# A change to a kernel

A Trainium2 kernel in Tile. Each change is traced through the code before it is run; then its result is given, and at the end why.

## The inputs

From the reference program:

~~~python
D_MODEL = 1024
BATCH = 1
SEQ = 2048
DEPTH = 1
DEC_BATCH = 1
DEC_SEQ = 64
PAST_LEN = 128
CHUNK = 64
Q_BLOCK = 128
A_HEADS = 4
A_QK_DIM = 64
A_V_DIM = 2 * A_QK_DIM
B_HEADS = 8
B_DIM = 64
A_WIDTH = A_HEADS * A_V_DIM
B_WIDTH = B_HEADS * B_DIM
MIX_WIDTH = A_WIDTH + B_WIDTH
ROT_DIM = A_QK_DIM // 4
ROPE_THETA = 500000.0
EPS = 1e-6
A_QK_WIDTH = A_HEADS * 2 * A_QK_DIM
IN_WIDTH = 2 * A_QK_WIDTH + 2 * A_WIDTH + 4 * B_WIDTH + B_HEADS
FORGET_BIAS = 3.0
kernel_name = "hybrid_diff_fox_stream_step"
F32 = jnp.float32
_first_inputs = setup_inputs
~~~

The reference program's inputs, by name, type and shape:

~~~text
x_prompt: float32 [1, 2048, 1024]
x_sample: float32 [1, 64, 1024]
cache_a_k: float32 [1, 1, 128, 4, 2, 64]
cache_a_v: float32 [1, 1, 128, 4, 128]
cache_b_k: float32 [1, 1, 128, 8, 64]
cache_b_v: float32 [1, 1, 128, 8, 64]
cache_b_logf: float32 [1, 1, 128, 8]
c_prompt: float32 [1, 1024]
c_sample: float32 [1, 1024]
norm_g: float32 [1, 1024]
w_ada: float32 [1, 1024, 3072]
b_ada: float32 [1, 3072]
w_in: float32 [1, 1024, 4104]
b_f: float32 [1, 8]
qn_a: float32 [1, 64]
kn_a: float32 [1, 64]
lam_q1: float32 [1, 64]
lam_k1: float32 [1, 64]
lam_q2: float32 [1, 64]
lam_k2: float32 [1, 64]
subln_g: float32 [1, 128]
qn_b: float32 [1, 64]
kn_b: float32 [1, 64]
w_out: float32 [1, 1024, 1024]
~~~

## The kernel

This version passes the check below. Parts that the changes do not touch are left out, as marked.

~~~python
from contextlib import ExitStack
import numpy as np
import concourse.bass as bass
import concourse.bass_isa as bass_isa
import concourse.tile as tile
from concourse import mybir
from concourse._compat import with_exitstack
F32 = mybir.dt.float32
F16 = mybir.dt.float16
BF16 = mybir.dt.bfloat16
I32 = mybir.dt.int32
AF = mybir.ActivationFunctionType
ALU = mybir.AluOpType
AX = mybir.AxisListType.X
PSUM = bass.MemoryType.PSUM
DRAM = bass.MemoryType.DRAM
D = 1024
KC = 8
# ... lines 19 to 26 left out
class Plan:
# ... lines 28 to 39 left out
    class Op:
        __slots__ = ("eng", "calls", "pos", "dur", "acc", "tiles", "preds", "succs", "npred", "rt", "start", "end", "idx", "hw", "prio", "first", "kind", "new", "dma", "block")
    class Eng:
        def __init__(self, plan, name, real):
            self._p, self._n, self._r = plan, name, real
# ... lines 45 to 48 left out
    def __init__(self, nc):
        self.ops, self.pos, self.tiles = [], -1e6, {}
        self.tags = {}
        self.pe, self.act, self.dve, self.pool, self.sp = (
            Plan.Eng(self, n, e) for n, e in zip(Plan.ENGINES, (nc.tensor, nc.scalar, nc.vector, nc.gpsimd, nc.sync)))
        self._mask = {}
        self.fresh, self.first, self.name = True, False, "start"
# ... lines 56 to 61 left out
        self.tiles[t.tensor.name] = info
        return t
    def event(self, pos, first=False, name="start"):
        self.pos, self.fresh, self.first, self.name = pos, True, first, name
    def access(self, ap):
# ... lines 67 to 69 left out
        if info["space"] == bass.MemoryType.DRAM:
            key = (tuple(ap.ap), ap.offset, "d")
            m = self._mask.get(key)
            if m is None:
                offs = [ap.offset]
                for st_, c in list(ap.ap)[:-1]:
                    offs = [o + st_ * i for o in offs for i in (range(c) if st_ else (0,))]
                st_, c = list(ap.ap)[-1]
# ... lines 78 to 86 left out
        dims = list(ap.ap)
        key = (tuple(dims), ap.offset, size)
        got = self._mask.get(key)
        if got is None:
            pst, pn = dims[0]
            p0, off = divmod(ap.offset, pst)
# ... lines 93 to 120 left out
    def record(self, eng, fn, method, a, kw):
# ... lines 122 to 140 left out
        else:
            o = Plan.Op()
            o.eng, o.calls, o.pos, o.dur, o.acc, o.idx, o.hw = eng, [], self.pos, 0.0, [], len(ops), 0.0
            o.first, o.kind = self.first, self.name + " " + eng + " d" * ("dma" in method)
# ... lines 145 to 149 left out
            o.hw, o.dur = dur
            o.block = "transpose" in method
        else:
            o.dur += dur
        o.acc += acc
    @staticmethod
    def run(ap):
        n = 1
        for s, c in reversed(list(ap.ap)[0 if bass.MemoryType.DRAM in str(ap.space) else 1:]):
            if s != n:
                break
            n *= c
        return n
    @staticmethod
    def count(ap):
        n = 1
        for _, c in list(ap.ap)[1:]:
            n *= c
        return n
    def cost(self, eng, method, a, kw, aw, ar):
# ... lines 170 to 176 stand in the diff
                return 625.0, 112.0 * n / 128 * list(ar[0].ap)[0][1] / 128
            ap, out = list(aw[0].ap), aw[0]
            src = ar[0]
            tot = 1
            for _, c in ap:
                tot *= c
            size = 4 if "32" in str(out.dtype) else 2
            row = size * min(self.run(x) for x in (out, src))
            return 450.0, tot * size / 360.0 * max(1.0, 512.0 / max(row, 64))
        if eng == "ACT":
            x = sum(93 for k in ("scale", "bias", "accum_out") if self.is_ap(kw.get(k)))
            if "Ln" in str(kw["func"]):
                x += 2560
            return 0.833 * n + (50 if psum(ar[0]) else 93) + x
        sc = sum(1 for k in ("scalar", "scalar1", "scalar2", "scale") if self.is_ap(kw.get(k)))
        if eng == "DVE":
            f32 = all("32" in str(x.dtype) and not psum(x) for x in aw[:1] + ar[:1])
            if method in ("tensor_scalar", "tensor_copy") and f32 and "accum_out" not in kw:
                return 66 + 0.521 * n + 62 * sc
# ... lines 196 to 207 left out
    def link(self):
        for o in self.ops:
# ... lines 210 to 223 left out
            for t in o.tiles:
                if t["seq"] is None:
                    seq = self.tags[t["tag"]][1]
                    t["seq"], t["first"] = len(seq), o
# ... lines 228 to 344 left out
    def prioritize(self, actual=False):
        t, at = 0.0, []
# ... lines 347 to 353 left out
        for (space, tag), (bufs, tiles) in self.tags.items():
            for a, b in zip(tiles, tiles[bufs:]):
                reuse[id(a)] = b["first"]
        for o in reversed(self.ops):
            if o.eng != "PE":
# ... lines 359 to 366 left out
                o.prio = -1e9 if o.first else d + self.SHIFT.get(o.kind, 0.0)
# ... lines 368 to 372 left out
def hybrid_layer_kernel(ctx: ExitStack, tc: tile.TileContext, x_prompt, x_sample, cache_a_k, cache_a_v,
# ... lines 374 to 378 left out
    plan = Plan(nc)
    pe, act, dve, pool, sp = plan.pe, plan.act, plan.dve, plan.pool, plan.sp
# ... lines 381 to 396 left out
    sb = ctx.enter_context(tc.tile_pool(name="sb", bufs=1))
    ps = ctx.enter_context(tc.tile_pool(name="ps", bufs=1, space=PSUM))
    dr = ctx.enter_context(tc.tile_pool(name="dr", bufs=1, space=DRAM))
    def st(shape, dt, name, tag=None, bufs=None):
        return plan.tile(sb, "SB", shape, dt, name, tag or name, bufs or 1)
    def S_tile(name):
        return plan.tile(ps, bass.MemoryType.PSUM, [128, 1024], F32, name, "S", 2)
    def Q_tile(name):
        return plan.tile(ps, bass.MemoryType.PSUM, [128, 512], F32, name, "qkv", 3)
    def O_tile(name):
        return plan.tile(ps, bass.MemoryType.PSUM, [128, 512], F32, name, "po", 1)
    hT_d = [plan.tile(dr, bass.MemoryType.DRAM, [128, 16, 256], F16, f"hTd{j}", f"hTd{j}", 1) for j in range(NB)]
    og_d = [plan.tile(dr, bass.MemoryType.DRAM, [256 if j < NB else TS, D], F32, f"ogd{j}", f"ogd{j}", 1) for j in range(NSL)]
    mod_d = plan.tile(dr, bass.MemoryType.DRAM, [2, 2, D], F32, "mod_d", "mod_d", 1)
    gate_d = plan.tile(dr, bass.MemoryType.DRAM, [2, D], F32, "gate_d", "gate_d", 1)
    nck_d = plan.tile(dr, bass.MemoryType.DRAM, [8, T], F32, "nck_d", "nck_d", 1)
    ncks_d = plan.tile(dr, bass.MemoryType.DRAM, [8, PAST + TS], F32, "ncks_d", "ncks_d", 1)
    def sigma(bound, name, tag=None, bufs=1, floor=True):
# ... lines 415 to 419 left out
        dve.tensor_scalar(out=s[:, 0:1], in0=e, scalar1=-1, scalar2=268 << 23, op0=ALU.mult, op1=ALU.add)
        dve.tensor_scalar(out=s[:, 1:2], in0=e, scalar1=14 << 23, scalar2=None, op0=ALU.subtract)
        return s.bitcast(F32)
    ring = [st([128, 2, WW], F16, f"wc{i}") for i in range(17)]
    free = list(range(17))
# ... lines 425 to 428 left out
    def w_load(g, k):
# ... lines 430 to 432 left out
        rows = w_in[k * 128:(k + 1) * 128, :]
        if g < 4:
            sp.dma_start(out=t[:, WF:WW].rearrange("p (s c) -> p s c", s=4),
                         in_=rows[:, 0:2048].rearrange("p (s c) -> p s c", s=4)[:, :, g * 128:(g + 1) * 128])
        else:
            p = g - 4
            sp.dma_start(out=t[:, WF:WF + 384].rearrange("p (s c) -> p s c", s=3),
                         in_=rows[:, 2048:3584].rearrange("p (s c) -> p s c", s=3)[:, :, p * 128:(p + 1) * 128])
            sp.dma_start(out=t[:, WF + 384:WW], in_=rows[:, 3592 + p * 128:3592 + (p + 1) * 128])
    f_box = []
    def f_load():
        f_box.append(st([128, KC, WF], F32, "fcols", tag="rt", bufs=1))
        sp.dma_start(out=f_box[0], in_=w_in[:, 3584:3592].rearrange("(k p) f -> p k f", p=128))
    def f_copy():
        for k in range(KC):
# ... lines 448 to 451 left out
    def w_max(g, k):
        if k == 0:
            wmx[g] = st([128, KC], F32, f"wmx{g}", tag="wmx", bufs=2)
        dve.tensor_reduce(out=wmx[g][:, k:k + 1], in_=rawv(g, k), axis=AX, op=ALU.max, apply_absolute_value=True)
    def w_sigma(g):
        m = st([128, 2], F32, f"wm1_{g}", tag="wm1", bufs=2)
        dve.tensor_reduce(out=m[:, 0:1], in_=wmx[g], axis=AX, op=ALU.max)
# ... lines 459 to 465 left out
    def w_unscale(g):
        u, s = usc[g], wsig[g]
        dve.tensor_scalar(out=u[:, 1:2], in0=s[:, 1:2], scalar1=sig_h[:, 1:2], scalar2=None, op0=ALU.mult)
        dve.tensor_scalar(out=u[:, 2:3], in0=u[:, 1:2], scalar1=0.5, scalar2=None, op0=ALU.mult)
        dve.tensor_scalar(out=u[:, 3:4], in0=s[:, 0:1], scalar1=sig_h[:, 0:1], scalar2=float(2.0 ** -25),
                          op0=ALU.mult, op1=ALU.mult)
    def w_coef(g):
        u = usc[g]
        if g < 4:
# ... lines 475 to 478 left out
            pool.tensor_scalar(out=sgw[g], in0=subg, scalar1=u[:, 5:6], scalar2=0.0, op0=ALU.mult, op1=ALU.add)
# ... lines 480 to 482 left out
    def w_split(g, k):
# ... lines 484 to 488 left out
        if g == 0:
            act.activation(out=hi, in_=src, func=AF.Copy, scale=usc[g][:, 0:1])
            dve.scalar_tensor_tensor(out=lo, in0=src, scalar=usc[g][:, 0:1], in1=hi, op0=ALU.mult, op1=ALU.subtract)
        else:
            pool.tensor_scalar(out=src, in0=src, scalar1=usc[g][:, 0:1], scalar2=0.0, op0=ALU.mult, op1=ALU.add)
            act.activation(out=hi, in_=src, func=AF.Copy)
            pool.tensor_tensor(out=lo, in0=src, in1=hi, op=ALU.subtract)
        free.append(raw.pop((g, k)))
    def w_free(g):
        for k in range(KC):
            free.append(next(i for i in range(17) if ring[i] is wsp[g, k]))
            del wsp[g, k]
    plan.event(-100, True)
    for k in range(W_FIRST):
        w_load(0, k)
    cc = st([128, 2, KC], F32, "cc")
    sp.dma_start(out=cc[:, 0, :], in_=c_prompt[0].rearrange("(p k) -> p k", k=KC))
    sp.dma_start(out=cc[:, 1, :], in_=c_sample[0].rearrange("(p k) -> p k", k=KC))
    wada_v = w_ada.rearrange("(p k) n -> p k n", k=KC)
    ADA_TAGS = (("PB", 2),) * 2 + (("E", 3),) * 3 + (("PT", 3),) * 3
    ada_w = {}
    def load_ada(n):
        tag, bufs = ADA_TAGS[n]
        hf, k = n // 4, 2 * (n % 4)
        t = ada_w[n] = st([128, 2, 2, 512], F32, f"wada{n}", tag=tag, bufs=bufs)
        for i in range(2):
            sp.dma_start(out=t[:, i], in_=wada_v[:, k + i, 0:2 * D].rearrange("p (s c) -> p s c", s=2)[:, :, hf * 512:hf * 512 + 512])
    bada = st([1, 2 * D], F32, "bada", tag="hT", bufs=2)
    sp.dma_start(out=bada, in_=b_ada[0:1, 0:2 * D])
    ident = st([128, 128], F32, "ident")
# ... lines 519 to 521 left out
    ones = st([1, 8], F32, "ones")
    dve.memset(ones, 1.0)
# ... lines 524 to 529 left out
    grow = st([128, 512], F32, "grow", tag="qd", bufs=1)
    cst = st([128, 3 * 128], F32, "cst", tag="u", bufs=2)
    sp.dma_start(out=cst, in_=consts[:, 0:384])
    for hf in range(2):
        sp.dma_start(out=grow[64 * hf + 32:64 * hf + 34, :], in_=norm_g[0:1, hf * 512:hf * 512 + 512].partition_broadcast(2))
    dve.tensor_copy(ident, cst[:, 0:128])
# ... lines 536 to 541 left out
        sp.dma_start(out=subg, in_=subln_g[0:1, :].partition_broadcast(128))
        sp.dma_start(out=bf_b, in_=b_f[0:1, :].partition_broadcast(128))
        dve.tensor_copy(mask_b16, cst[:, 128:384].rearrange("p (a b) -> p a b", a=2))
        dve.tensor_copy(maskS, cst[0:64, 256:320])
    cth = st([128, 2, KC], F32, "cth")
    cs = st([128, KC, 2], F32, "cs")
    act.activation(out=cth, in_=cc, func=AF.Tanh, scale=0.5)
    dve.scalar_tensor_tensor(out=cth, in0=cth, scalar=1.0, in1=cc, op0=ALU.add, op1=ALU.mult)
    dve.tensor_scalar(out=cs.rearrange("p k i -> p i k"), in0=cth, scalar1=0.5, scalar2=None, op0=ALU.mult)
# ... lines 551 to 557 left out
    def make_coefs():
        sqk = {}
        for i in range(4):
            b = st([128, 1], F32, f"gb{i}")
            dve.tensor_reduce(out=b, in_=g4[:, i, :], axis=AX, op=ALU.max, apply_absolute_value=True)
            dve.tensor_scalar(out=b, in0=b, scalar1=12.0, scalar2=None, op0=ALU.mult)
            sqk[i] = sigma(b, f"sg{i}")
        for b in range(2):
            sq, sk = sqk[2 * b], sqk[2 * b + 1]
            gt = st([128, 4, 64], F32, f"gain{b}")
            dve.tensor_scalar(out=gt[:, 0:2, :], in0=g4[:, 2 * b:2 * b + 1, :].broadcast_to([128, 2, 64]),
                              scalar1=sq[:, 0:1], scalar2=None, op0=ALU.mult)
            dve.tensor_copy(gt[:, 2:4, :], g4[:, 2 * b + 1:2 * b + 2, :].broadcast_to([128, 2, 64]))
            gain[b] = gt
            cf = st([128, 4], F32, f"cf{b}")
            dve.tensor_scalar(out=cf[:, 1:2], in0=sq[:, 1:2], scalar1=-0.125, scalar2=None, op0=ALU.mult)
            dve.tensor_scalar(out=cf[:, 0:1], in0=cf[:, 1:2], scalar1=sk[:, 1:2], scalar2=None, op0=ALU.mult)
            dve.tensor_scalar(out=cf[:, 3:4], in0=sq[:, 0:1], scalar1=-8.0, scalar2=None, op0=ALU.mult)
            dve.tensor_scalar(out=cf[:, 2:3], in0=cf[:, 3:4], scalar1=sk[:, 0:1], scalar2=None, op0=ALU.mult)
            nalpha[b], nalphaS[b], ninva[b], ninvaS[b] = cf[:, 0:1], cf[:, 1:2], cf[:, 2:3], cf[:, 3:4]
            sigk[b] = sk[:, 0:1]
        for i in range(2):
            dve.tensor_tensor_reduce(out=lt, in0=lamv[:, 2 * i, :], in1=lamv[:, 2 * i + 1, :], scale=1.0, scalar=0.0,
                                     op0=ALU.mult, op1=ALU.add, accum_out=lam[:, i:i + 1])
        act.activation(out=lam[:, 0:2], in_=lam[:, 0:2], func=AF.Exp)
        dve.tensor_scalar(out=lam[:, 2:3], in0=lam[:, 0:1], scalar1=lam[:, 1:2], scalar2=float(LAM_INIT),
                          op0=ALU.subtract, op1=ALU.add)
        dve.memset(lams[:, 0:1], 1.0)
        dve.tensor_scalar(out=lams[:, 1:2], in0=lam[:, 2:3], scalar1=-1.0, scalar2=None, op0=ALU.mult)
        dve.tensor_tensor(out=lam[:, 3:4], in0=lam[:, 2:3], in1=lams[:, 1:2], op=ALU.max)
        dve.tensor_scalar(out=lam[:, 3:4], in0=lam[:, 3:4], scalar1=1.0, scalar2=1.0 / P14, op0=ALU.add, op1=ALU.mult)
        dve.reciprocal(out=lam[:, 4:5], in_=ilamc)
        dve.tensor_scalar(out=lamc, in0=lams, scalar1=lam[:, 4:5], scalar2=None, op0=ALU.mult)
        dve.tensor_scalar(out=subg, in0=subg, scalar1=float(1.0 - LAM_INIT), scalar2=None, op0=ALU.mult)
        dve.tensor_scalar(out=subgS, in0=subg[0:64], scalar1=0.5, scalar2=None, op0=ALU.mult)
    mod_ps = {}
    WARM0, WARM1 = 9, 10
    modr = st([128, 512], F32, "modr", tag="sq", bufs=1)
    gsP = st([128, D], F32, "gsP", tag="nk", bufs=5)
    gsS = st([64, D], F32, "gsS", tag="nk", bufs=5)
# ... lines 598 to 625 stand in the diff
            sp.dma_start(out=mod_d[:, s, hf * 512:hf * 512 + 512], in_=modr[c:c + 2, :])
    def mod_load(i):
        for s in range(2):
            t = ((shP, gsP), (shS, gsS))[i][s]
            sp.dma_start(out=t, in_=mod_d[i:i + 1, s, :].partition_broadcast(128 - 64 * i))
    def warm(n):
        for _ in range(n):
            pe.matmul(mod_ps["w"], ident_b, ident_b.unsqueeze(1).broadcast_to([128, 4, 128]), start=True, stop=True)
    def gate_load(k):
        if k == 0:
            mod_ps["b"] = st([1, D], F32, "badag", tag="xh", bufs=2)
            sp.dma_start(out=mod_ps["b"], in_=b_ada[0:1, 2 * D:3 * D])
        ada_w["g", k] = st([128, D], F32, f"wadag{k}", tag="nk", bufs=5)
        sp.dma_start(out=ada_w["g", k], in_=wada_v[:, k, 2 * D:3 * D])
    def gate_mm(k):
        if k == 0:
            mod_ps["g"] = Q_tile("gatep")
        for c in range(4):
            p, cols = mod_ps["g"][32 * c:32 * c + 2, 0:256], slice(c * 256, c * 256 + 256)
            pe.matmul(p, cs[:, k, :], ada_w["g", k][:, cols], start=(k == 0), stop=False)
            if k == KC - 1:
                pe.matmul(p, ones[0:1, 0:2], mod_ps["b"][0:1, cols], start=False, stop=True)
    def gate_out():
        r = st([128, 256], F32, "gaterow", tag="skq", bufs=1)
        for c in range(4):
            a = slice(32 * c, 32 * c + 2)
            act.activation(out=r[a, :], in_=mod_ps["g"][a, 0:256], func=AF.Copy)
            sp.dma_start(out=gate_d[:, c * 256:c * 256 + 256], in_=r[a, :])
    x_t, hT = {}, {}
    XE = 1
    hTs = st([128, 16, 64], F16, "hTs")
    def x_load(j, t):
        P = 128 if j < NB else TS
        if 0 < j <= XE:
            if t == 0:
                x_t[j] = st([128, 2, D], F32, f"x{j}", tag="E", bufs=3)
            x_t[j, t] = x_t[j][:, t, :]
        else:
            x_t[j, t] = st([128, D], F32, f"x{j}_{t}", tag="xh", bufs=2)
        src = xp[(2 * j + t) * 128:(2 * j + t + 1) * 128, :] if j < NB else xs
        sp.dma_start(out=x_t[j, t][0:P, :], in_=src)
    hrs, hhl = {}, {}
    def h_stat(j, t):
        P = 128 if j < NB else TS
        junk = st([128, D], F32, f"junk{j}_{t}", tag="nk", bufs=5)
        r = st([128, 2], F32, f"hr{j}_{t}", tag="hr", bufs=4)
        x = x_t[j, t][0:P, :]
        act.activation(out=junk[0:P, :], in_=x, func=AF.Square, accum_out=r[0:P, 0:1])
# ... lines 674 to 696 stand in the diff
        gs, sh = (gsP, shP) if j < NB else (gsS, shS)
        dve.scalar_tensor_tensor(out=x, in0=x, scalar=hrs[j, t][0:P, 1:2], in1=gs[0:P, :], op0=ALU.mult, op1=ALU.mult)
        dve.tensor_tensor(out=x, in0=x, in1=sh[0:P, :], op=ALU.add)
    def h_split(j, t):
        P = 128 if j < NB else TS
        x = x_t[j, t][0:P, :].rearrange("p (k c) -> p k c", c=128)
        hl = st([128, KC, 2, 128], F16, f"hl{j}_{t}", tag="PB", bufs=2)
        act.activation(out=hl[0:P, :, 0, :], in_=x, func=AF.Copy, scale=sig_h[0:P, 0:1])
        dve.scalar_tensor_tensor(out=hl[0:P, :, 1, :], in0=x, scalar=sig_h[0:P, 0:1], in1=hl[0:P, :, 0, :], op0=ALU.mult, op1=ALU.subtract)
        hhl[j, t] = hl
    def h_trans(j, t):
        if j < NB:
            if t == 0:
                hT[0, j] = st([128, 16, 256], F16, f"hT0_{j}", tag="hT", bufs=2)
            sp.dma_start_transpose(out=hT[0, j][:, :, t * 128:(t + 1) * 128],
                                   in_=hhl.pop((j, t)).rearrange("p k a b -> p (k a b)"))
            if t == 1:
                h_store(j)
        else:
            sp.dma_start_transpose(out=hTs, in_=hhl.pop((j, t))[0:TS].rearrange("p k a b -> p (k a b)"))
    def h_store(j):
        for a in range(0, 16, 8):
            sp.dma_start(out=hT_d[j][:, a:a + 8, :], in_=hT[0, j][:, a:a + 8, :])
    def h_load(g, j):
        hT[g, j] = st([128, 16, 256], F16, f"hT{g}_{j}", tag="hT", bufs=2)
        sp.dma_start(out=hT[g, j], in_=hT_d[j])
# ... lines 723 to 729 stand in the diff
    for n in range(8):
        load_ada(n)
        if n in (3, 5):
            x_load(0, (n - 3) // 2)
    plan.event(-100, name="first w")
    f_copy()
    for k in range(KC):
        w_max(0, k)
    w_sigma(0)
    for k in range(KC):
        w_split(0, k)
# ... lines 741 to 746 stand in the diff
            mod_mm(hf, k)
            if 8 * hf + k >= WARM0:
                plan.event(-95.5 + 8 * hf + k)
# ... lines 750 to 757 stand in the diff
        warm(3)
    plan.event(-79, name="second x")
    mod_load(0)
    for j in range(1, XE + 1):
        for t in range(2):
# ... lines 763 to 778 stand in the diff
    ropeP = st([128, NT, 2, 16], F32, "ropeP")
    sp.dma_start(out=ropeP, in_=rope.rearrange("(t p) a b -> p t a b", p=128))
    ropeS = st([64, 1, 2, 16], F32, "ropeS")
    sp.dma_start(out=ropeS, in_=rope[PAST:PAST + TS].unsqueeze(1))
    load_small()
    make_coefs()
    w_coef(0)
    mod_load(1)
    lf = st([128, NT + 1, 8], F32, "lf")
    dve.memset(lf[:, NT, :], 0.0)
    qk_ps, z_ps, g1_t, u_t, n_t = {}, {}, {}, {}, {}
    qT, KT, VT, qd_t, kd_t, rs_t = {}, {}, {}, {}, {}, {}
    def inp(g, j, t, k0, k1):
        if k0 == 0:
            qk_ps[g, j, t] = Q_tile(f"q{g}_{j}_{t}")
            if g == 0 and j == 0 and t == 0:
                qk_ps["f"] = Q_tile("qf")
        p = qk_ps[g, j, t]
        for k in range(k0, k1):
            w = wsp[g, k]
            hi, lo = w[:, 0, WF:WW], w[:, 1, WF:WW]
            if j < NB:
                h, c = hT[g, j], slice(t * 128, t * 128 + 128)
# ... lines 802 to 804 left out
                if g == 0:
                    pe.matmul(f_cols(2 * j + t), h0, w[:, :, 0:WF], start=(k == 0), stop=False)
                    pe.matmul(f_cols(2 * j + t)[:, 0, :], h1, w[:, 0, 0:WF], start=False, stop=(k == KC - 1))
                pe.matmul(p, h1, hi, start=False, stop=(k == KC - 1))
            else:
                h = hTs[:, 2 * k:2 * k + 2, :].rearrange("p a b -> p (a b)")
                pe.matmul(p, h, hi, start=(k == 0), stop=(k == KC - 1))
# ... lines 812 to 814 left out
                if g == 0:
                    pe.matmul(f_cols(2 * j), h, w[:, :, 0:WF], start=(k == 0), stop=(k == KC - 1))
    def f_cols(i):
        return qk_ps["f"][:, i * 2 * WF:(i + 1) * 2 * WF].rearrange("p (a f) -> p a f", f=WF)
    def f_evac():
        s = usc[0]
        p = qk_ps["f"][:, 0:NT * 2 * WF].rearrange("p (t a f) -> p t a f", a=2, f=WF)
        act.activation(out=lf[:, 0:NT, :], in_=p[:, :, 1, :], func=AF.Copy, scale=s[:, 1:2])
        dve.scalar_tensor_tensor(out=lf[:, 0:NT, :], in0=p[:, :, 0, :], scalar=s[:, 1:2], in1=lf[:, 0:NT, :], op0=ALU.mult, op1=ALU.add)
        p = f_cols(NT)
        m = st([64, 3, WF], F32, "lowf")
        act.activation(out=m[:, 0:2, :], in_=p[64:128], func=AF.Copy, scale=s[64:128, 1:2])
        act.activation(out=m[:, 2, :], in_=p[0:64, 1, :], func=AF.Copy, scale=s[0:64, 1:2])
        dve.scalar_tensor_tensor(out=lf[0:64, NT, :], in0=p[0:64, 0, :], scalar=s[0:64, 1:2], in1=m[:, 0, :], op0=ALU.mult, op1=ALU.add)
        for i in (1, 2):
            dve.tensor_tensor(out=lf[0:64, NT, :], in0=lf[0:64, NT, :], in1=m[:, i, :], op=ALU.add)
    def u_tile(g, j):
        return st([128, 2, 384], F32, f"u{g}_{j}", tag="xh" if (g > 1 or g == 1 and j >= 6) and j % 2 else "u", bufs=2)
    def q_evac(g, j, t):
# ... lines 834 to 836 left out
        act.activation(out=u[:, t, :], in_=qk_ps[g, j, t][:, 0:384], func=AF.Copy, scale=s)
    def z_post(g, j, t):
# ... lines 839 to 842 left out
        act.activation(out=w, in_=z, func=AF.Tanh, scale=usc[g][:, 2:3])
        dve.scalar_tensor_tensor(out=w, in0=w, scalar=1.0, in1=z, op0=ALU.add, op1=ALU.mult)
        qk_ps.pop((g, j, t))
        if t == 1 and g < 4:
            pool.tensor_tensor(out=g1_t[g, j], in0=g1_t[g, j], in1=sgw[g].unsqueeze(1).broadcast_to([128, 2, 128]), op=ALU.mult)
    def q_evac_s(g):
        u = u_t[g, NB] = u_tile(g, NB)
        m = st([64, 512], F32, f"lowr{g}", tag="sq", bufs=1)
        p, s = qk_ps.pop((g, NB, 0)), usc[g]
        act.activation(out=m, in_=p[64:128, :], func=AF.Copy, scale=s[64:128, 1:2])
        for t, a, b in ((0, 0, 384), (1, 384, 512)):
            dve.scalar_tensor_tensor(out=u[0:64, t, 0:b - a], in0=p[0:64, a:b], scalar=s[0:64, 1:2], in1=m[:, a:b], op0=ALU.mult, op1=ALU.add)
    def z_post_s(g):
# ... lines 856 to 858 left out
        act.activation(out=w, in_=z, func=AF.Tanh, scale=0.5)
        dve.scalar_tensor_tensor(out=w, in0=w, scalar=1.0, in1=z, op0=ALU.add, op1=ALU.mult)
# ... lines 861 to 864 left out
    def out_rows(ap, g, j):
        c = slice((g % 4) * 128, (g % 4) * 128 + 128)
# ... lines 867 to 869 left out
    def ep_square(g, j):
        P, nt = dims(j)
        u = u_t[g, j]
        sp.dma_start(out=out_rows(ovs[g // 4, int(j == NB)], g, j), in_=u[0:P, 0:nt, 256:384])
        sq = st([128, 2, 256], F32, f"sq{g}_{j}", tag="sq", bufs=1)
        act.activation(out=sq[0:P, 0:nt, :], in_=u[0:P, 0:nt, 0:256], func=AF.Square)
        r = rs_t[g, j] = st([128, 8], F32, f"rs{g}_{j}", tag="rs", bufs=2)
        dve.tensor_reduce(out=r[0:P, 0:4 * nt], in_=sq[0:P, 0:nt, :].rearrange("p t (a d) -> p (t a) d", d=64), axis=AX, op=ALU.add)
    def ep_rstd(g, j):
# ... lines 879 to 881 left out
        pool.tensor_scalar(out=rr, in0=rr, scalar1=1.0 / 64, scalar2=EPS, op0=ALU.mult, op1=ALU.add)
        pool.tensor_tensor(out=rr, in0=rr, in1=mhalf[0:P, 0:4 * nt], op=ALU.pow)
    def ep_v(g, j):
        u = u_t[g, j]
        hf, b0 = (2 * j) // 8, (2 * j) % 8
        if b0 == 0:
            VT[g, hf] = st([128, 8, 2, 128], F16, f"VT{g}_{hf}", tag="VT", bufs=3)
        v = VT[g, hf]
        sv = usc[g][:, 3:4]
        if g < 4:
            src = u[:, :, 256:384]
            hi, lo = v[:, b0:b0 + 2, 0, :], v[:, b0:b0 + 2, 1, :]
            act.activation(out=hi, in_=src, func=AF.Copy, scale=sv)
            dve.scalar_tensor_tensor(out=lo, in0=src, scalar=sv, in1=hi, op0=ALU.mult, op1=ALU.subtract)
        else:
            for s in range(2):
                src = u[:, :, 256 + s * 64:256 + (s + 1) * 64]
                hi, lo = v[:, b0:b0 + 2, s, 0:64], v[:, b0:b0 + 2, s, 64:128]
                act.activation(out=hi, in_=src, func=AF.Copy, scale=sv)
                dve.scalar_tensor_tensor(out=lo, in0=src, scalar=sv, in1=hi, op0=ALU.mult, op1=ALU.subtract)
    def ep_apply(g, j):
# ... lines 903 to 906 left out
        rb = r[0:P, 0:4 * nt].rearrange("p (t a) -> p t a", t=nt).unsqueeze(3).broadcast_to([P, nt, 4, 64])
        dve.tensor_tensor(out=n, in0=n, in1=rb, op=ALU.mult)
    def ep_gain(g, j):
# ... lines 910 to 912 left out
        gb = gain[g // 4][0:P].rearrange("p a d -> p (a d)").unsqueeze(1).broadcast_to([P, nt, 256])
        pool.tensor_tensor(out=n, in0=n, in1=gb, op=ALU.mult)
        if g < 4:
            tb = ropeP[:, 2 * j:2 * j + 2] if j < NB else ropeS
            t1 = st([128, 2, 2, 4, 16], F32, f"rt{g}_{j}", tag="rt", bufs=1)
            for t in range(nt):
                x = u[0:P, t, 0:256].rearrange("p (a d) -> p a d", d=64)
                a, b = t1[0:P, 0, t], t1[0:P, 1, t]
                bc = lambda ap: ap.unsqueeze(1).broadcast_to([P, 4, ap.shape[-1]])
# ... lines 922 to 924 left out
                pool.tensor_tensor(out=x[:, :, 0:16], in0=a, in1=b, op=ALU.add)
    def ep_kout(g, j):
        P, nt = dims(j)
        sp.dma_start(out=out_rows(oks[g // 4, int(j == NB)], g, j), in_=u_t[g, j][0:P, 0:nt, 128:256])
    def ep_hi(g, j):
        u = u_t[g, j]
        qd = st([128, 2, 2, 2, 2, 64], F16, f"qd{g}_{j}", tag="qd", bufs=1)
        kd = st([128, 2, 2, 2, 64], F16, f"kd{g}_{j}", tag="kd", bufs=1)
        qd_t[g, j], kd_t[g, j] = qd, kd
        for t in range(2):
            q = u[:, t, 0:128].rearrange("p (a d) -> p a d", d=64).unsqueeze(2).broadcast_to([128, 2, 2, 64])
            act.activation(out=qd[:, t, :, 0], in_=q, func=AF.Copy)
        k = u[:, :, 128:256].rearrange("p t (a d) -> p t a d", d=64)
        act.activation(out=kd[:, :, :, 0, :], in_=k, func=AF.Copy, scale=sigk[g // 4])
    def ep_lo(g, j):
        u, qd, kd = u_t[g, j], qd_t[g, j], kd_t[g, j]
        for t in range(2):
            q = u[:, t, 0:128].rearrange("p (a d) -> p a d", d=64).unsqueeze(2).broadcast_to([128, 2, 2, 64])
            pool.tensor_tensor(out=qd[:, t, :, 1], in0=q, in1=qd[:, t, :, 0], op=ALU.subtract)
            k = u[:, t, 128:256].rearrange("p (a d) -> p a d", d=64)
            dve.scalar_tensor_tensor(out=kd[:, t, :, 1, :], in0=k, scalar=sigk[g // 4], in1=kd[:, t, :, 0, :],
                                     op0=ALU.mult, op1=ALU.subtract)
    def ep_trans(g, j):
        hf, b0 = (2 * j) // 8, (2 * j) % 8
        if b0 == 0:
            KT[g, hf] = st([128, 8, 2, 128], F16, f"KT{g}_{hf}", tag="KT", bufs=3)
        sp.dma_start_transpose(out=KT[g, hf][:, b0:b0 + 2].rearrange("p b s t -> p (b s) t"),
                               in_=kd_t.pop((g, j)).rearrange("p t s h d -> p (t s h d)"))
        q = st([128, 8, 128], F16, f"qT{g}_{j}", tag="qT", bufs=2)
        sp.dma_start_transpose(out=q, in_=qd_t.pop((g, j)).rearrange("p t s h w d -> p (t s h w d)"))
# ... lines 955 to 965 left out
    def qk_chunk(g, j, t, s, ci):
        i = 2 * j + t
        c0, w = chunks(i)[ci]
        Sp = S_tile(f"S{g}_{i}_{s}_{ci}")
# ... lines 970 to 972 left out
        for hl in range(2):
            for p0, pw in pieces:
                pe.matmul(Sp[:, p0:p0 + pw], qT[g, j][:, t * 4 + s * 2 + hl, :],
                          kt[:, p0 // 128:(p0 + pw) // 128, s, :], start=(hl == 0), stop=(hl == 1))
                if last and hl == 0 and p0 + pw == w:
                    m0 = 64 if g < 4 else 0
                    pe.matmul(Sp[:, w - 128 + m0:w], ident_b, mask_b16[:, g // 4, m0:128], start=False, stop=False)
        if ci == 0:
            E_t[g, i, s] = st([128, 2048], F32, f"E{g}_{i}_{s}", tag="E", bufs=3)
# ... lines 982 to 985 left out
        E, sm = E_t[g, i, s], st_t[g, i, s]
        m = sm[:, 2 * s + ci:2 * s + ci + 1]
        init = 3e38 if ci == 0 else sm[:, 2 * s:2 * s + 1]
        if g < 4:
            dve.tensor_scalar(out=E[:, c0:c0 + w], in0=Sp[:, 0:w], scalar1=nalpha[0], scalar2=init,
                              op0=ALU.mult, op1=ALU.min, accum_out=m)
        else:
            dve.tensor_tensor_reduce(out=E[:, c0:c0 + w], in0=Sp[:, 0:w], in1=nk_t[g, s, ci][:, 0:w], scale=nalpha[1],
                                     scalar=init, op0=ALU.add, op1=ALU.min, accum_out=m)
    def row_exp(g, i, s):
        L = (i + 1) * 128
        E, sm = E_t[g, i, s], st_t[g, i, s]
        n = 2 * s + len(chunks(i)) - 1
        act.activation(out=E[:, 0:L], in_=E[:, 0:L], func=AF.Exp, scale=-1.0, bias=sm[:, n:n + 1],
                       accum_out=sm[:, 4 + s:5 + s])
    def PB_new(g, i, s):
        PB_t[g, i, s] = st([128, 16, 2, 128], F16, f"PB{g}_{i}_{s}", tag="PB", bufs=2)
# ... lines 1003 to 1014 left out
    def row_hi_B(g, i, s):
        nb = i + 1
        E, sm, PB = E_t[g, i, s], st_t[g, i, s], PB_new(g, i, s)
        if on_pool(i, s):
            pool.tensor_scalar(out=E[:, 0:nb * 128], in0=E[:, 0:nb * 128], scalar1=sm[:, 6:7], scalar2=0.0, op0=ALU.mult, op1=ALU.add)
            act.activation(out=PB[:, 0:nb, 0, :], in_=E[:, 0:nb * 128].rearrange("p (b c) -> p b c", c=128), func=AF.Copy)
            return
        act.activation(out=PB[:, 0:nb, 0, :], in_=E[:, 0:nb * 128].rearrange("p (b c) -> p b c", c=128), func=AF.Copy,
                       scale=sm[:, 6:7])
    def row_lo_B(g, i, s):
        nb = i + 1
        E, sm, PB = E_t.pop((g, i, s)), st_t.pop((g, i, s)), PB_t[g, i, s]
        if on_pool(i, s):
            pool.tensor_tensor(out=PB[:, 0:nb, 1, :], in0=E[:, 0:nb * 128].rearrange("p (b c) -> p b c", c=128), in1=PB[:, 0:nb, 0, :], op=ALU.subtract)
            return
        dve.scalar_tensor_tensor(out=PB[:, 0:nb, 1, :], in0=E[:, 0:nb * 128].rearrange("p (b c) -> p b c", c=128),
                                 scalar=sm[:, 6:7], in1=PB[:, 0:nb, 0, :], op0=ALU.mult, op1=ALU.subtract)
    def row_t_A(g, i):
        L = (i + 1) * 128
        act.activation(out=E_t[g, i, 1][:, 0:L], in_=E_t[g, i, 1][:, 0:L], func=AF.Copy, scale=st_t[g, i, 0][:, 7:8])
    def row_a_A(g, i):
        L = (i + 1) * 128
        E1, E2 = E_t.pop((g, i, 0)), E_t[g, i, 1]
        dve.scalar_tensor_tensor(out=E2[:, 0:L], in0=E1[:, 0:L], scalar=st_t[g, i, 0][:, 6:7], in1=E2[:, 0:L],
                                 op0=ALU.mult, op1=ALU.add)
    def row_hi_A(g, i):
        nb = i + 1
        act.activation(out=PB_new(g, i, 0)[:, 0:nb, 0, :], in_=E_t[g, i, 1][:, 0:nb * 128].rearrange("p (b c) -> p b c", c=128),
                       func=AF.Copy)
    def row_lo_A(g, i):
        nb = i + 1
        E2, PB = E_t.pop((g, i, 1)), PB_t[g, i, 0]
        pool.tensor_tensor(out=PB[:, 0:nb, 1, :], in0=E2[:, 0:nb * 128].rearrange("p (b c) -> p b c", c=128),
                          in1=PB[:, 0:nb, 0, :], op=ALU.subtract)
    def row_trans(g, i, s):
        nb = i + 1
        PB = PB_t.pop((g, i, s))
        PT_t[g, i, s] = st([128, 32, 128], F16, f"PT{g}_{i}_{s}", tag="PT", bufs=3)
        for b0 in range(0, nb, 8):
            b1 = min(nb, b0 + 8)
            sp.dma_start_transpose(out=PT_t[g, i, s][:, 2 * b0:2 * b1, :], in_=PB[:, b0:b1].rearrange("p b h c -> p (b h c)"))
    o_ps, og_t, or_t = {}, {}, {}
    def pv(g, i, s, part, n):
        if part == 0 and s == 0:
            o_ps[g, i] = O_tile(f"o{g}_{i}")
# ... lines 1060 to 1072 left out
    def og_dst(g, j):
        c = slice(g * 128, g * 128 + 128)
# ... lines 1075 to 1080 left out
        sp.dma_start(out=og_dst(g, j), in_=og_t.pop((g, j))[0:P, 0:nt, :])
    def outA_sq(g, i, j, t):
# ... lines 1083 to 1086 left out
        kw = dict(scale=usc[g][0:P, 4:5]) if j < NB else {}
        act.activation(out=og_t[g, j][0:P, t, :], in_=o_ps[g, i][0:P, 0:128], func=AF.Square, accum_out=r[0:P, :], **kw)
        pool.tensor_scalar(out=r[0:P], in0=r[0:P], scalar1=1.0 / 128, scalar2=EPS, op0=ALU.mult, op1=ALU.add)
# ... lines 1090 to 1097 left out
    def outB(g, i, j, t):
# ... lines 1099 to 1103 left out
        act.activation(out=w2, in_=o[:, :, 1, :], func=AF.Copy)
        dve.tensor_tensor(out=w2, in0=o[:, :, 0, :], in1=w2, op=ALU.add)
# ... lines 1106 to 1109 left out
    def smp_load(g):
        c = slice((g % 4) * 128, (g % 4) * 128 + 128)
        kc, vc = (kc_a, vc_a) if g < 4 else (kc_b, vc_b)
        sc["kv"] = st([128, 2, 128], F32, f"skv{g}", tag="skv", bufs=1)
        sp.dma_start(out=sc["kv"][:, 0, :], in_=kc[:, c])
        sp.dma_start(out=sc["kv"][:, 1, :], in_=vc[:, c])
        if g >= 4:
# ... lines 1117 to 1120 left out
            pool.tensor_tensor(out=sc["nk"][:, :, 128:192], in0=sc["nk"][:, :, 128:192],
                               in1=maskS.unsqueeze(1).broadcast_to([64, 2, 64]), op=ALU.add)
# ... lines 1123 to 1131 left out
    def smp_S(g):
        p = S_tile(f"sS{g}")
        b = g // 4
        E = st([128, 2, 256], F32, f"sE{g}", tag="xh", bufs=2)
# ... lines 1136 to 1139 left out
        for s in range(2):
# ... lines 1141 to 1144 left out
            else:
                dve.tensor_tensor_reduce(out=E[0:64, s, 0:192], in0=p[0:64, s * 512:s * 512 + 192], in1=sc["nk"][:, s, :],
                                         scale=nalphaS[1][0:64], scalar=3e38, op0=ALU.add, op1=ALU.min, accum_out=m)
# ... lines 1148 to 1198 left out
        sp.dma_start(out=olf_p[0, 0].rearrange("(t p) h -> p t h", p=128), in_=lf[:, 0:NT, :])
        sp.dma_start(out=olf_s[0, 0], in_=lf[0:TS, NT, :])
    def forget_2():
# ... lines 1202 to 1208 left out
        sp.dma_start(out=tri, in_=consts[:, 384:512])
        sp.dma_start(out=carry, in_=consts[:, 512:640])
        sp.dma_start(out=lfc, in_=cache_b_logf[0, 0])
# ... lines 1212 to 1219 left out
        sp.dma_start(out=nck_d.rearrange("h (t c) -> (h t) c", c=128), in_=cum[0:n, :])
# ... lines 1221 to 1227 left out
        cs = st([8, 192], F32, "cumsr", tag="skq", bufs=1)
        dve.tensor_scalar(out=cs, in0=p2[0:8, 0:192], scalar1=ninvaS[1][0:8], scalar2=None, op0=ALU.mult)
        sp.dma_start(out=ncks_d, in_=cs)
# ... lines 1231 to 1257 left out
        sp.dma_start(out=t, in_=gate_d[i:i + 1, :].partition_broadcast(128))
# ... lines 1259 to 1265 left out
        sp.dma_start(out=ogx[b, t][0:P, :], in_=og_d[b][t * 128:t * 128 + P, :])
    def og_split(b, t):
# ... lines 1268 to 1274 left out
        hl = ogh[b, t] = st([128, KC, 2, 128], F16, f"oghl{b}_{t}", tag=("KT", "VT")[t], bufs=3)
# ... lines 1276 to 1283 left out
        sp.dma_start_transpose(out=dst, in_=ogh.pop((b, t))[0:P].rearrange("p k a b -> p (k a b)"))
# ... lines 1285 to 1320 left out
        sp.dma_start(out=dst, in_=yt)
# ... lines 1322 to 1334 left out
    for ix, g in enumerate(ORDER):
# ... lines 1336 to 1349 left out
        for j in range(NSL):
# ... lines 1351 to 1392 left out
            if j < NB:
                rows = [(t, s) for t in range(2) for s in range(2)]
# ... lines 1395 to 1475 left out
        plan.event(pos, name=fn.__name__ + (" first" if pos < NSL else " last" if pos >= 7 * NSL else ""))
# ... lines 1477 to 1520 left out
~~~

## The check

Each version is built for the chip and then run in the instruction-level simulator with its race detector on. The run must end, and the outputs must be finite and agree with the reference within bounds. A version can fail by a data race, a semaphore race, a deadlock, NaN or inf, wrong values, a read of memory that it has not written, or a refusal by the build. The simulator fills memory that was never written with NaN and refuses most reads of bytes that still belong to an earlier tile. Tile gives a tile its slot at its first write; tiles of one tag take their slots in the order in which the code first writes them, while other ready work may be reordered; a deadlock over slots is found when the kernel is built.

## Change 1, to the kernel above

~~~diff
--- before.py
+++ after.py
@@ -170,7 +170,9 @@
         psum = lambda x: bass.MemoryType.PSUM in str(x.space)
         if eng == "PE":
             n = self.count(aw[0]) * (4 if "float32" in str(ar[0].dtype) else 1)
-            return max(25.0, n / 2.4 * (0.55 if self.count(ar[0]) <= 32 else 1) + 2.5)
+            if self.count(ar[0]) <= 64 and aw[0].offset >= list(aw[0].ap)[0][0]:
+                return 25.0
+            return max(25.0, n / 2.4 + 2.5)
         n = max(self.count(x) for x in aw[:1] + ar[:1])
         if "dma" in method:
             if "transpose" in method:
@@ -592,38 +594,37 @@
         dve.tensor_scalar(out=subgS, in0=subg[0:64], scalar1=0.5, scalar2=None, op0=ALU.mult)
     mod_ps = {}
     WARM0, WARM1 = 9, 10
-    modr = st([128, 512], F32, "modr", tag="sq", bufs=1)
+    modr = st([2, 2, D], F32, "modr", tag="hT", bufs=2)
     gsP = st([128, D], F32, "gsP", tag="nk", bufs=5)
     gsS = st([64, D], F32, "gsS", tag="nk", bufs=5)
     shP = st([128, D], F32, "shP", tag="nk", bufs=5)
     shS = st([64, D], F32, "shS", tag="nk", bufs=5)
     hb = st([128, 8], F32, "hb")
-    dve.memset(hb, 2.0 ** -46)
+    modc = st([128, 2, 17], F32, "modc")
+    dve.memset(modc[:, :, 16:17], 2.0 ** -46)
+    modk = st([128, 2, KC], F32, "modk")
     def mod_mm(hf, k):
         for s in range(2):
             c, o = 32 * (2 * hf + s), s * D + hf * 512
             if k == 0:
-                pe.matmul(mod_ps["p"][c:c + 2, :], ones[0:1, 0:2], bada[0:1, o:o + 512], start=True, stop=False)
-            pe.matmul(mod_ps["p"][c:c + 2, :], cs[:, k, :], ada_w[4 * hf + k // 2][:, k % 2, s, :], start=False, stop=(k == KC - 1))
+                pe.matmul(mod_ps[s][c:c + 2, :], ones[0:1, 0:2], bada[0:1, o:o + 512], start=True, stop=False)
+            pe.matmul(mod_ps[s][c:c + 2, :], cs[:, k, :], ada_w[4 * hf + k // 2][:, k % 2, s, :], start=False, stop=(k == KC - 1))
     def mod_evac(hf):
         a, b = slice(64 * hf, 64 * hf + 2), slice(64 * hf + 32, 64 * hf + 34)
-        p = mod_ps["p"]
-        act.activation(out=modr[a, :], in_=p[a, :], func=AF.Copy)
-        dve.scalar_tensor_tensor(out=modr[b, :], in0=p[b, :], scalar=1.0, in1=grow[b, :], op0=ALU.add, op1=ALU.mult)
-    def mod_max(hf):
+        c = slice(hf * 512, hf * 512 + 512)
+        act.activation(out=modr[:, 0, c], in_=mod_ps[0][a, :], func=AF.Copy)
+        dve.scalar_tensor_tensor(out=modr[:, 1, c], in0=mod_ps[1][b, :], scalar=1.0, in1=grow[b, :], op0=ALU.add, op1=ALU.mult)
+    def mod_cols(hf):
+        if hf == 0:
+            mod_ps["c"] = O_tile("modc")
         for s in range(2):
-            a = slice(64 * hf + 32 * s, 64 * hf + 32 * s + 2)
-            dve.tensor_reduce(out=hb[a, s:s + 1], in_=modr[a, :], axis=AX, op=ALU.max, apply_absolute_value=True)
-    def mod_rows(hf):
-        for s in (1, 0):
-            c = 64 * hf + 32 * s
-            p = mod_ps[hf, s] = S_tile(f"mod{s}")[:, 0:512] if hf == 0 else Q_tile("mod2") if s else O_tile("mod3")
             plan.event(plan.pos + 0.1, name="mod")
-            pe.matmul(p, ident[c:c + 2, c:c + 1].broadcast_to([2, 128]), modr[c:c + 2, :], start=True, stop=True)
-    def mod_store(hf):
+            for k in range(4 * hf, 4 * hf + 4):
+                o = 2 * (8 * s + k)
+                pe.matmul(mod_ps["c"][:, o:o + 2], modr[:, s, k * 128:(k + 1) * 128], ident[0:2, 0:2], start=True, stop=True)
+    def mod_store():
         for s in range(2):
-            c = 64 * hf + 32 * s
-            sp.dma_start(out=mod_d[:, s, hf * 512:hf * 512 + 512], in_=modr[c:c + 2, :])
+            sp.dma_start(out=mod_d[:, s, :], in_=modr[:, s, :])
     def mod_load(i):
         for s in range(2):
             t = ((shP, gsP), (shS, gsS))[i][s]
@@ -674,23 +675,22 @@
         pool.tensor_scalar(out=r[0:P, 1:2], in0=r[0:P, 0:1], scalar1=1.0 / D, scalar2=EPS, op0=ALU.mult, op1=ALU.add)
         pool.tensor_tensor(out=r[0:P, 1:2], in0=r[0:P, 1:2], in1=mhalf[0:P, 0:1], op=ALU.pow)
         hrs[j, t] = r
-    def h_first(t, hf):
-        a = slice(hf * 512, hf * 512 + 512)
-        x = x_t[0, t][:, a]
-        dve.scalar_tensor_tensor(out=x, in0=x, scalar=hrs[0, t][:, 1:2], in1=mod_ps[hf, 1], op0=ALU.mult, op1=ALU.mult)
-        dve.tensor_tensor(out=x, in0=x, in1=mod_ps[hf, 0], op=ALU.add)
-    def h_first_split(t, hf):
-        if hf == 0:
-            hhl[0, t] = st([128, KC, 2, 128], F16, f"hl0_{t}", tag="PB", bufs=2)
-        a = slice(4 * hf, 4 * hf + 4)
-        x, hl = x_t[0, t].rearrange("p (k c) -> p k c", c=128)[:, a], hhl[0, t][:, a]
-        act.activation(out=hl[:, :, 0, :], in_=x, func=AF.Copy, scale=sig_h[:, 0:1])
-        dve.scalar_tensor_tensor(out=hl[:, :, 1, :], in0=x, scalar=sig_h[:, 0:1], in1=hl[:, :, 0, :], op0=ALU.mult, op1=ALU.subtract)
-    def h_first_trans(t, hf):
-        if t == 0 and hf == 0:
+    def h0_prep(t):
+        x = x_t[0, t]
+        pool.tensor_scalar(out=x, in0=x, scalar1=hrs[0, t][:, 1:2], scalar2=0.0, op0=ALU.mult, op1=ALU.add)
+        p = S_tile(f"xT{t}")
+        for k in range(KC):
+            pe.transpose(p[:, k * 128:(k + 1) * 128], x[:, k * 128:(k + 1) * 128], ident)
+        if t == 0:
+            hT["x"] = st([128, KC, 256], F32, "xT", tag="E", bufs=3)
+        act.activation(out=hT["x"][:, :, t * 128:(t + 1) * 128], in_=p.rearrange("p (k c) -> p k c", c=128), func=AF.Copy)
+    def h0_make(k):
+        x, s = hT["x"][:, k, :], modk
+        if k == 0:
             hT[0, 0] = st([128, 16, 256], F16, "hT0_0", tag="hT", bufs=2)
-        sp.dma_start_transpose(out=hT[0, 0][:, 8 * hf:8 * hf + 8, t * 128:(t + 1) * 128],
-                               in_=hhl[0, t][:, 4 * hf:4 * hf + 4].rearrange("p k a b -> p (k a b)"))
+        dve.tensor_scalar(out=x, in0=x, scalar1=s[:, 1, k:k + 1], scalar2=s[:, 0, k:k + 1], op0=ALU.mult, op1=ALU.add)
+        act.activation(out=hT[0, 0][:, 2 * k, :], in_=x, func=AF.Copy)
+        dve.tensor_tensor(out=hT[0, 0][:, 2 * k + 1, :], in0=x, in1=hT[0, 0][:, 2 * k, :], op=ALU.subtract)
     def h_make(j, t):
         P = 128 if j < NB else TS
         x = x_t[j, t][0:P, :]
@@ -723,7 +723,7 @@
     def h_same(g, j):
         hT[g, j] = hT[0, j]
     plan.event(-100, True)
-    mod_ps["p"], mod_ps["w"] = Q_tile("modp"), Q_tile("modw")
+    mod_ps[0], mod_ps[1], mod_ps["w"] = Q_tile("modsh"), Q_tile("modsc"), Q_tile("modw")
     for k in range(W_FIRST, KC):
         w_load(0, k)
     f_load()
@@ -741,6 +741,9 @@
     plan.event(-100, name="first x")
     h_stat(0, 0)
     h_stat(0, 1)
+    for t in range(2):
+        plan.event(-97 + 0.1 * t, name="first x")
+        h0_prep(t)
     for hf in range(2):
         for k in range(KC):
             plan.event(-96 + 8 * hf + k)
@@ -750,9 +753,9 @@
                 warm(3)
         plan.event(-95.5 + 8 * hf + 7, name="mod")
         mod_evac(hf)
-        mod_max(hf)
-        mod_rows(hf)
-        mod_store(hf)
+        mod_cols(hf)
+    plan.event(-79, name="rows")
+    mod_store()
     for n in range(WARM1):
         plan.event(-80 + 0.1 * n)
         warm(3)
@@ -763,16 +766,16 @@
             x_load(j, t)
             h_stat(j, t)
     plan.event(-70, name="mod")
+    mc = modc[:, :, 0:16].rearrange("p s (k i) -> p s k i", i=2)
+    dve.tensor_copy(modc[:, :, 0:16], mod_ps["c"][:, 0:32].rearrange("p (s n) -> p s n", s=2))
+    dve.tensor_reduce(out=hb[:, 0:2], in_=modc, axis=AX, op=ALU.max, apply_absolute_value=True)
     pool.partition_all_reduce(hb[:, 2:4], hb[:, 0:2], 128, bass_isa.ReduceOp.absmax)
     dve.scalar_tensor_tensor(out=hb[:, 4:5], in0=hb[:, 3:4], scalar=33.0, in1=hb[:, 2:3], op0=ALU.mult, op1=ALU.add)
     sig_h = sigma(hb[:, 4:5], "sig_h", floor=False)
-    for t in range(2):
-        plan.event(-70, name=f"first h{t}")
-        for hf in range(2):
-            h_first(t, hf)
-        for hf in range(2):
-            h_first_split(t, hf)
-            h_first_trans(t, hf)
+    dve.tensor_scalar(out=modk, in0=mc[:, :, :, 0], scalar1=sig_h[:, 0:1], scalar2=None, op0=ALU.mult)
+    for k in range(KC):
+        plan.event(-70 + k, name="first h")
+        h0_make(k)
     plan.event(-50, name="small")
     h_store(0)
     w_unscale(0)
~~~

### Trace

1. Hunks in order.
- `cost`: new PE estimate; changes Plan priorities.
- `modr` becomes [2,2,D] F32 on tag "hT" (bufs 2), was tag "sq". The `hb` memset goes; new `modc` [128,2,17] and `modk` [128,2,8].
- `mod_mm`, `mod_evac`: two PSUM tiles `mod_ps[0]`, `mod_ps[1]`; evacuation to `modr` partitions 0:2.
- `mod_cols` replaces `mod_max`/`mod_rows`: matmuls into an O tile (tag "po"). `mod_store` runs once.
- `h0_prep`, `h0_make` replace `h_first*`: PE transposes into S tiles, `xT` on tag "E", `hT0_0` on "hT".
- Three Q tiles (tag "qkv", bufs 3) instead of two.
- `h0_prep` is called at -97; `modc`, `hb[:, 0:2]`, `modk` are filled at -70.

2. Tag "hT", two slots. First writes in code order: `bada` (DMA), `modr` (`mod_evac(0)`), `hT0_0` (`h0_make(0)`), then `hT0_1`. `hT0_0` takes the slot of `bada`, whose last reader is the `k == 0` matmul of `mod_mm(1, 0)`; that needs no later "hT" tile. `hT0_1` can take the slot of `modr`, last read by `mod_cols(1)` and `mod_store`. Both need only `mod_evac(1)`. Size: `modr` is 2·1024·4 = 8192 B, `hT0_0` is 16·256·2 = 8192 B, so the slot does not grow. No cycle.

3. Tag "E", three slots. `ADA_TAGS` puts wada2, wada3, wada4 there, filling all three. `xT` (8·256·4 = 8192 B) is the fourth tile. It waits for wada2, read by `mod_mm(0, 4)` and `mod_mm(0, 5)` (index 4·0 + k//2 = 2). In the code `h0_prep` stands before those matmuls. Can the stalled `act.activation(out=hT["x"]...)` block them? They need `cs`, `bada`, wada2 and the Q tiles. `cs` comes from the Tanh written earlier. None needs `xT` or an S slot, and other ready work may be reordered around the waiting copy. The transposes hold xT0 and xT1, exactly the two "S" slots. Next on "E" is `x1`, which takes wada3's slot after `mod_mm(0, 7)`. `xT` frees after `h0_make(7)`, which needs only `modk`, `xT` and the slot of step 2. The dependency graph is acyclic. Plan's own issue loop (lines 228 to 344) is left out.

4. Tag "qkv". modsh, modsc and modw fill three slots. The first `inp` needs `q0_0_0` and `qf`. modsh and modsc free at `mod_evac(1)`, modw after the last `warm`; none depends on `inp`. "po": `modc` frees at the `tensor_copy` at -70, before any `pv`. Banks: 2·2 + 3 + 1 = 8, unchanged.

5. `mod_mm` accumulation. c = 32·(2hf+s): (0,0) gives 0, (0,1) 32, (1,0) 64, (1,1) 96. So `mod_ps[0]` holds partitions 0:2 and 64:66, `mod_ps[1]` 32:34 and 96:98. Each group opens with `start=True`. The Trainium skill, "PSUM — Partial Sum Buffer", states that a first matmul clears bits only in the quadrants it writes, so hf = 1 leaves hf = 0 alone. `mod_evac` reads a = 0:2, 64:66 from `mod_ps[0]` and b = 32:34, 96:98 from `mod_ps[1]`: the same partitions. `grow[b]` is loaded at `64 * hf + 32`. `mod_evac(0)` reads banks that hf = 1 matmuls write; these are accesses within one tile, which Tile serializes.

6. Partition shift in `mod_evac`. ACT reads at 0 or 64 and writes at 0; both are quadrant starts, the form of `act.activation(out=m, in_=p[64:128, :]...)`. The DVE op has `in0` in PSUM at 32 or 96, `in1` in SBUF at the same start, an immediate scalar, and output at partition 0. The Trainium skill, "VectorE: DVE Perf Modes", states that the refusal compares the start partitions of the SBUF inputs. Here there is one SBUF input and one PSUM input, and its model of held instructions treats the output quadrant apart from the inputs. Two partitions, 512 columns on every operand.

7. `mod_cols`. lhsT is `modr[:, s, k*128:(k+1)*128]`, [2,128]; rhs is `ident[0:2, 0:2]`; both start at partition 0, both F32. Output [128,2] with out[p,i] = modr[i,s,128k+p]. Column o = 2(8s+k): (s0,k0) 0, (s0,k3) 6, (s1,k0) 16, (s0,k4) 8, (s1,k7) 30. All of 0:32 is written once. hf = 0 reads k 0..3, columns 0:512, written by `mod_evac(0)`; hf = 1 reads 512:1024. Does each `start=True` destroy its neighbours? It clears bits, not data, and nothing accumulates. All 16 share row tile 0 and one tiling mode, so no two row tiles meet in the bank.

8. `modc`, `hb`. The copy maps column 16s+n to `modc[:, s, n]`, n = 2k+i, matching `"p s (k i)"`. Column 16 is the memset 2^-46, so the reduce reads 17 written columns. It writes `hb[:, 0:2]` on all 128 partitions, which replaces the removed memset. Printed reads of `hb`: 0:2, then 2:4 from the all-reduce, then 4:5; each is written first. `hb[:, 2]` is the shift bound and `hb[:, 3]` the scale bound over both rows and halves, as before. The body of `sigma` is partly left out; it receives only `hb[:, 4:5]`.

9. `modk` = `mc[:, :, :, 0]`·σ: shape [128,2,8], steps 17 and 2, row i = 0, which is `c_prompt`. `s[:, 1, k]` is (1+scale)·g·σ and `s[:, 0, k]` shift·σ for feature 128k+p. Both pointer scalars are F32 at partition 0.

10. `h0_prep`. The pool op scales `x_t[0, t]` in SBUF by rstd. Its neighbour on GpSimd wrote `r[:, 1:2]`; Tile tracks that read-after-write, and the partitions are the same. `h_stat`'s Square reads x earlier, also tracked. Transposes: F32 in, F32 out, as the PSUM rule for transposes requires. k = 0 writes columns 0:128, k = 3 384:512 (bank 0), k = 4 512:640 (bank 1), k = 7 896:1024; none crosses a bank. The ACT copy reads 1024 columns, within the 4K PSUM limit in the Trainium skill, "ScalarE: Activation LUTs". Out is [128,8,128] at token columns t·128. t = 0 and 1 cover 0:256.

11. `h0_make`. x·(gs·σ) + sh·σ = σ·h, the value the old split produced. k = 0 writes slices 0 (hi), 1 (lo); k = 4 writes 8, 9; k = 7 writes 14, 15. The old `(k a b)` transpose gave slice 2k+a with feature b on the partition, the same layout `inp` and `h_store` read. σ is built from exponent bits, so folding it in is exact. In-place DVE, ACT copy, DVE subtract are tracked on `xT` and `hT0_0`.

12. Removed blocks. `mod_max`, `mod_rows` and `h_first*` held no explicit waits. `hhl[0, t]` is no longer made; the printed `h_trans` pops only what `h_split` sets, and the calls (lines 1351 onward) are left out. `mod_store()` stands before `mod_load(0)` and covers all of `mod_d` [2,2,D]: `mod_d[i, s]` = `modr[i, s]`.

13. Space: 68·2 + 64 B are added, 8 KiB tiles reuse existing slots; no sum needed.

14. Weighing. No printed line gives a fault. The riskiest new access is the write of `xT`, the fourth "E" tile, coded before the matmuls that free its slot. It closes on `ada_w[4 * hf + k // 2]` in `mod_mm`, whose inputs do not depend on `xT`. Second is the shifted DVE output in `mod_evac`. The forecast is a pass, with a slot deadlock as the main residual risk.

Verdict before the run: it passes the check (chance of passing: 77 in 100).

### Result

The version passed the check.

## Why change 1 passed

A near version failed with a data race:

~~~text
PsumBankConflict: PSUM bank conflict (core 0): PE WRITE(modc_158) and the earlier PE WRITE(modc_158) both use PSUM bank 7, partitions 0-31, and nothing orders them: the earlier instruction is PE instruction #52 and engine PE is only synchronized with PE instructions through #30. PSUM collision: two Tensor Engine matmuls from different row tiles (stationary operands at SBUF partitions 0 and 32, tiling mode 32x128) write the same PSUM bank quadrant (partitions 0-127 and 0-127) without ordering. The PE array runs different row tiles of one tiling mode concurrently; on trn2 this is NRT error 1004 (PSUM_COLLISION) at 4 or more fp32 columns per matmul and silently wrong sums at 1-2 columns.
[cut]
~~~

From that version to this one:

~~~diff
--- before.py
+++ after.py
@@ -595,5 +595,5 @@
     mod_ps = {}
     WARM0, WARM1 = 9, 10
-    modr = st([128, 512], F32, "modr", tag="sq", bufs=1)
+    modr = st([2, 2, D], F32, "modr", tag="hT", bufs=2)
     gsP = st([128, D], F32, "gsP", tag="nk", bufs=5)
     gsS = st([64, D], F32, "gsS", tag="nk", bufs=5)
@@ -612,19 +612,18 @@
     def mod_evac(hf):
         a, b = slice(64 * hf, 64 * hf + 2), slice(64 * hf + 32, 64 * hf + 34)
-        act.activation(out=modr[a, :], in_=mod_ps[0][a, :], func=AF.Copy)
-        dve.scalar_tensor_tensor(out=modr[b, :], in0=mod_ps[1][b, :], scalar=1.0, in1=grow[b, :], op0=ALU.add, op1=ALU.mult)
+        c = slice(hf * 512, hf * 512 + 512)
+        act.activation(out=modr[:, 0, c], in_=mod_ps[0][a, :], func=AF.Copy)
+        dve.scalar_tensor_tensor(out=modr[:, 1, c], in0=mod_ps[1][b, :], scalar=1.0, in1=grow[b, :], op0=ALU.add, op1=ALU.mult)
     def mod_cols(hf):
         if hf == 0:
             mod_ps["c"] = O_tile("modc")
         for s in range(2):
-            c = 64 * hf + 32 * s
             plan.event(plan.pos + 0.1, name="mod")
-            for q in range(4):
-                o = 2 * (8 * s + 4 * hf + q)
-                pe.matmul(mod_ps["c"][:, o:o + 2], modr[c:c + 2, q * 128:(q + 1) * 128], ident[c:c + 2, c:c + 2], start=True, stop=True)
-    def mod_store(hf):
+            for k in range(4 * hf, 4 * hf + 4):
+                o = 2 * (8 * s + k)
+                pe.matmul(mod_ps["c"][:, o:o + 2], modr[:, s, k * 128:(k + 1) * 128], ident[0:2, 0:2], start=True, stop=True)
+    def mod_store():
         for s in range(2):
-            c = 64 * hf + 32 * s
-            sp.dma_start(out=mod_d[:, s, hf * 512:hf * 512 + 512], in_=modr[c:c + 2, :])
+            sp.dma_start(out=mod_d[:, s, :], in_=modr[:, s, :])
     def mod_load(i):
         for s in range(2):
@@ -756,6 +755,6 @@
         mod_evac(hf)
         mod_cols(hf)
-        plan.event(-79, name="rows")
-        mod_store(hf)
+    plan.event(-79, name="rows")
+    mod_store()
     for n in range(WARM1):
         plan.event(-80 + 0.1 * n)
~~~

The riskiest place is `mod_cols`: 16 small matmuls write one PSUM tile, `mod_ps["c"]`, each over 128 partitions, columns 0:32.

The rule comes from the Trainium skill, "PSUM — Partial Sum Buffer", and the message agrees: matmuls from different row tiles of one tiling mode must not write one bank quadrant unordered. The page and the message both give error 1004 at 4 or more columns and silently wrong sums at 1-2. These matmuls write 2 columns.

The near version read `modr[c:c + 2, ...]` and `ident[c:c + 2, c:c + 2]` with `c = 64 * hf + 32 * s`: stationary starts at 0, 32, 64, 96. The message names `modc_158`, bank 7, partitions 0 and 32, which by that formula are hf = 0, s = 0 and s = 1.

The passing version moves both rows to partition 0 in `mod_evac` (`out=modr[:, 0, c]`, `out=modr[:, 1, c]`), on a tile of shape `[2, 2, D]`. Then `modr[:, s, k * 128:(k + 1) * 128], ident[0:2, 0:2]` keeps all 16 matmuls in one row tile, where queue order is enough. The kernel above had stationary operands `ident[c:c + 2, c:c + 1]` at 0, 32, 64, 96 too, but `mod_rows` gave each its own PSUM tile. A chip run of this version: not run.

The trace in hindsight. The forecast was right. Step 7 decided it: "All 16 share row tile 0 and one tiling mode", with columns 0:32 each written once. Step 14 ranked the `xT` slot on tag "E" as the riskiest access and left the shared `modc` bank out of its ranking, though that is where the near version failed. Step 3 rested on Plan's left-out issue loop, step 8 on the partly hidden `sigma`, step 12 on left-out calls to `h_trans`. The pass settles the slot deadlock doubt and shows that the build accepts the shifted DVE output of step 6; it settles nothing about the chip.

To carry over. When a change packs several small-K matmuls into one PSUM tile, list the start partition of each stationary operand. If they differ (0, 32, 64, 96) within one tiling mode while the outputs share a bank quadrant, queue order on TensorE does not separate them.
